# A change to a kernel

A Trainium2 kernel in Tile. Each change is traced through the code before it is run; then its result is given, and at the end why.

## The inputs

From the reference program:

~~~python
D_MODEL = 1024
BATCH = 1
SEQ = 512
DEPTH = 1
CHUNK = 64
Q_BLOCK = 128
PLE_DIM = 256
EPS = 1e-6
NEG_INF = -1e30
MLA_HEADS = 8
MLA_Q_RANK = 256
MLA_KV_RANK = 128
MLA_NOPE = 64
MLA_ROPE = 32
MLA_QK = MLA_NOPE + MLA_ROPE
MLA_V = 64
ROPE_THETA = 10000.0
DIFF_HEADS = 4
DIFF_QK = 64
DIFF_V = 2 * DIFF_QK
MIX_WIDTH = MLA_HEADS * MLA_V + DIFF_HEADS * DIFF_V
NUM_BUCKETS = 32
MAX_DISTANCE = 1024
D_FF = 2816
CONV_WIDTH = 3
OFF_Q_LAT = 0
OFF_KV_LAT = OFF_Q_LAT + MLA_Q_RANK
OFF_K_ROPE = OFF_KV_LAT + MLA_KV_RANK
OFF_DIFF_Q = OFF_K_ROPE + MLA_ROPE
OFF_DIFF_K = OFF_DIFF_Q + DIFF_HEADS * 2 * DIFF_QK
OFF_DIFF_V = OFF_DIFF_K + DIFF_HEADS * 2 * DIFF_QK
IN_COLS = OFF_DIFF_V + DIFF_HEADS * DIFF_V
kernel_name = 'hybrid_mla_diffattn_convffn_ple'
~~~

The reference program's inputs, by name, type and shape:

~~~text
x: float32 [1, 512, 1024]
p: float32 [1, 1, 512, 256]
attn_norm_g: float32 [1, 1024]
w_in: float32 [1, 1024, 1952]
q_lat_norm_g: float32 [1, 256]
w_uq: float32 [1, 256, 768]
kv_lat_norm_g: float32 [1, 128]
w_ukv: float32 [1, 128, 1024]
mla_q_norm_g: float32 [1, 96]
mla_k_norm_g: float32 [1, 96]
diff_q_norm_g: float32 [1, 64]
diff_k_norm_g: float32 [1, 64]
lambda_q1: float32 [1, 64]
lambda_k1: float32 [1, 64]
lambda_q2: float32 [1, 64]
lambda_k2: float32 [1, 64]
diff_out_norm_g: float32 [1, 128]
rel_bias: float32 [32, 4]
w_out: float32 [1, 1024, 1024]
ffn_norm_g: float32 [1, 1024]
w_gate: float32 [1, 1024, 2816]
w_up: float32 [1, 1024, 2816]
conv_w: float32 [1, 3, 2816]
conv_b: float32 [1, 2816]
w_down: float32 [1, 2816, 1024]
ple_norm_g: float32 [1, 1024]
w_ple_gate: float32 [1, 1024, 1024]
w_ple_proj: float32 [1, 256, 1024]
~~~

## The kernel

This version passes the check below.

~~~python
import math
from contextlib import ExitStack
import numpy as np
import concourse.bass as bass
import concourse.tile as tile
from concourse import mybir
from concourse._compat import with_exitstack
from concourse.masks import make_identity
F32 = mybir.dt.float32
F32R = mybir.dt.float32r
I32 = mybir.dt.int32
AF = mybir.ActivationFunctionType
ALU = mybir.AluOpType
AX = mybir.AxisListType
PS = bass.MemoryType.PSUM
DR = bass.MemoryType.DRAM
P = 128
T = 512
NT = 4
D = 1024
NK = D // P
EPS = 1e-6
MASK = 1e30
H = 8
QK = 96
DH = 4
F = 2816
NF = F // P
LAM0 = 0.8 - 0.6 * math.exp(-0.3 * 0)
NR = 640
C_ATT = 0
C_QL = C_ATT + 8
C_KVL = C_QL + 2
C_GQ = C_KVL + 1
C_GK = C_GQ + 1
C_DGQ = C_GK + 1
C_DGK = C_DGQ + 1
C_OUT = C_DGK + 1
C_CW = C_OUT + 1
C_CB = C_CW + 3 * NF
C_FFN = C_CB + NF
C_PLE = C_FFN + NK
NCOL = C_PLE + NK
OUT = (D, T)
DOWN_GROUPS = (6, 6, 6, 4)
FILL_LAT = 5
FILL_LAT2 = 3
FILL_UP = 0
FILL_QK = 4
FILL_MLA7 = (0, 0, 0, 0)
FILL_MLA = (1, 1, 1, 2)
FILL_DIFF = ((1, 1, 1, 2),) * 2 + ((1, 1, 2, 2),) * 2
PM = 5
NW = 5
WARM = 14
def _f32(ap):
    return ap.bitcast(F32)
@with_exitstack
def hybrid_block(ctx: ExitStack, tc: tile.TileContext, a: dict, out: bass.AP):
    nc = tc.nc
    V, S, G, TE = nc.vector, nc.scalar, nc.gpsimd, nc.tensor
    ctx.enter_context(tc.manual_schedule(engines={mybir.EngineType.PE}))
    sb = ctx.enter_context(tc.tile_pool(name="sb", bufs=1))
    sm = ctx.enter_context(tc.tile_pool(name="sm", bufs=2))
    pp_ = ctx.enter_context(tc.tile_pool(name="ps", bufs=1, space=PS))
    dram = ctx.enter_context(tc.tile_pool(name="scr", bufs=1, space=DR))
    def bank(tag, name):
        return pp_.tile([P, 512], F32, tag=tag, bufs={"acc": 2, "lg": 3, "tp": 2, "ob": 1}[tag], name=name)
    def tt(name, dtype=F32):
        return sb.tile([P, T], dtype, tag="tt", bufs=16, name=name)
    def sq_tile(name):
        return sb.tile([P, D], F32, tag="sq", bufs=2, name=name)
    def pm_tile(name):
        return sb.tile([P, T], F32, tag="pm", bufs=PM, name=name)
    def pt_tile(name):
        return sb.tile([P, T], F32, tag="pt", bufs=2, name=name)
    def xn_tile(name):
        return sb.tile([P, D], F32, tag="xn", bufs=4, name=name)
    def kv_tile(name, dtype=F32):
        return sb.tile([P, NT, H, 160], dtype, tag="kv", name=name)
    def th_tile(name):
        return sb.tile([P, T], F32R, tag="th", bufs=8, name=name), sb.tile([P, T], F32R, tag="tl", bufs=8, name=name + "l")
    def small(name, shape):
        return sb.tile(shape, F32, name=name)
    def load_raw(src, n, name):
        raw = sb.tile([P, 1024], F32, tag="raw", bufs=3, name=f"raw_{name}")
        nc.sync.dma_start(raw[:, :n], src)
        return raw
    def load_w(src, n, name, eng=None):
        raw = load_raw(src, n, name)
        hi = sb.tile([P, 1024], F32R, tag="hi", bufs=NW, name=f"hi_{name}")
        lo = sb.tile([P, 1024], F32R, tag="lo", bufs=NW, name=f"lo_{name}")
        S.copy(hi[:, :n], raw[:, :n])
        (eng or V).tensor_tensor(lo[:, :n], raw[:, :n], _f32(hi[:, :n]), op=ALU.subtract)
        return hi, lo
    def mm3(ps, blocks, first=True, last=True):
        n = len(blocks)
        for i, (xh, xl, wh, wl) in enumerate(blocks):
            TE.matmul(ps, xh, wh, start=first and i == 0, stop=False)
            TE.matmul(ps, xh, wl, start=False, stop=False)
            TE.matmul(ps, xl, wh, start=False, stop=last and i == n - 1)
    def rsqrt(y, m, n, gt=None):
        V.tensor_scalar(y.bitcast(I32), m.bitcast(I32), -0.5, 0x5F3759DF, op0=ALU.mult, op1=ALU.add)
        if n == 1:
            t = sm.tile([P, 1], F32, tag="rs_1", name="rs_1")
            for c in (3.0, 12.0, 768.0):
                V.tensor_scalar(t, y, y, m, op0=ALU.mult, op1=ALU.mult)
                V.scalar_tensor_tensor(y, t, -c, y, op0=ALU.add, op1=ALU.mult)
            V.tensor_scalar(y, y, -1.0 / 8192, None, op0=ALU.mult)
            return
        g, t = gt or (sm.tile([P, 64], F32, tag=f"rs_{i}", name=f"rs_{i}")[:, :n] for i in "gt")
        V.tensor_tensor(g, y, m, op=ALU.mult)
        for i in range(3):
            V.scalar_tensor_tensor(t, g, -0.5, y, op0=ALU.mult, op1=ALU.mult)
            V.scalar_tensor_tensor(y, t, 1.5, y, op0=ALU.add, op1=ALU.mult)
            if i < 2:
                V.scalar_tensor_tensor(g, t, 1.5, g, op0=ALU.add, op1=ALU.mult)
    def rms(y, ss, n, width, m=None, gt=None):
        m = sm.tile([P, 64], F32, tag="rs_m", name="rs_m")[:, :n] if m is None else m
        V.tensor_scalar(m, ss, 1.0 / width, EPS, op0=ALU.mult, op1=ALU.add)
        rsqrt(y, m, n, gt)
    def sumsq(x, out_, ss):
        V.tensor_tensor_reduce(out=out_, in0=x, in1=x, scale=1.0, scalar=0.0, op0=ALU.mult, op1=ALU.add, accum_out=ss)
    def split(h_, l_, src, col=None):
        if col is None:
            S.copy(h_, src)
            V.tensor_tensor(l_, src, _f32(h_), op=ALU.subtract)
        else:
            S.activation(h_, src, AF.Identity, scale=col)
            V.scalar_tensor_tensor(l_, src, col, _f32(h_), op0=ALU.mult, op1=ALU.subtract)
    tsl = [slice(t * P, (t + 1) * P) for t in range(NT)]
    ones, warm = small("ones", [P, P]), small("warm", [P, 1])
    V.memset(ones, 1.0)
    S.activation(warm, ones[:, :1], AF.Exp)
    wps = bank("ob", "warm")
    for i in range(WARM):
        TE.matmul(wps[:, :P], ones, ones, start=True, stop=True)
    cols = small("cols", [P, NCOL])
    nc.sync.dma_start(cols, a["cols"])
    xh, xl, wa = [], [], []
    for kq in range(4):
        raw = xn_tile(f"xT{kq}")
        wr = sb.tile([P, 1024], F32, tag="raw", bufs=3, name=f"raw_a{kq}")
        wh, wl = (sb.tile([P, 1024], F32R, tag=i, bufs=NW, name=f"{i}_a{kq}") for i in ("hi", "lo"))
        wa.append((wh, wl))
        if kq:
            nc.sync.dma_start(raw.rearrange("p (k t) -> p k t", t=T), a["xT"][2 * kq * P:(2 * kq + 2) * P, :].rearrange("(k p) t -> p k t", p=P))
            nc.sync.dma_start(wr[:, :832], a["w_a"][kq])
        for j in range(2):
            k = 2 * kq + j
            xs, ws = raw[:, j * T:j * T + T], slice(416 * j, 416 * j + 416)
            if kq == 0:
                nc.sync.dma_start(xs, a["xT"][k * P:(k + 1) * P, :])
                nc.sync.dma_start(wr[:, ws], a["w_a"][kq][:, ws])
            h_, l_ = th_tile(f"xh{k}")
            split(h_, l_, xs, cols[:, C_ATT + k:C_ATT + k + 1])
            xh.append(h_)
            xl.append(l_)
            if kq == 0:
                split(wh[:, ws], wl[:, ws], wr[:, ws])
        if kq:
            split(wh[:, :832], wl[:, :832], wr[:, :832])
    ident = small("ident", [P, P])
    make_identity(nc, ident)
    def xblocks(k0, k1, t, wh, wl, n):
        return [
            (xh[k][:, tsl[t]], xl[k][:, tsl[t]], wh[:, (k - k0) * n:(k - k0 + 1) * n], wl[:, (k - k0) * n:(k - k0 + 1) * n])
            for k in range(k0, k1)
        ]
    zps = [bank("acc" if t < 2 else "lg", f"zA{t}") for t in range(NT)]
    for kq in range(4):
        for t in range(NT):
            mm3(zps[t][:, :416], xblocks(2 * kq, 2 * kq + 2, t, *wa[kq], 416), kq == 0, kq == 3)
    ssx, rx = small("ssx", [P, NT]), small("rx", [P, NT])
    xq = kv_tile("xq").rearrange("p t h d -> p t (h d)")
    for t in range(NT):
        nc.sync.dma_start(xq[:, t, :D], a["x"][tsl[t], :])
        if t % 2:
            sumsq(xq[:, t, :D], xq[:, t, :D], ssx[:, t:t + 1])
        else:
            S.activation(xq[:, t, :D], xq[:, t, :D], AF.Square, accum_out=ssx[:, t:t + 1])
    rms(rx, ssx, NT, D)
    ssl, sskr, rl = small("ssl", [P, NT, 2]), small("sskr", [P, NT]), small("rl", [P, NT, 2])
    za = []
    for t in range(NT):
        z_ = tt(f"za{t}")[:, :416]
        S.activation(z_, zps[t][:, :416], AF.Identity, scale=rx[:, t:t + 1])
        za.append(z_)
        for c0, c1, ss in ((0, 256, ssl[:, t, 0:1]), (256, 384, ssl[:, t, 1:2]), (384, 416, sskr[:, t:t + 1])):
            sumsq(z_[:, c0:c1], pt_tile("jk")[:, :c1 - c0], ss)
    V.tensor_scalar(ssl[:, :, 0], ssl[:, :, 0], 0.5, None, op0=ALU.mult)
    rms(rl.rearrange("p t c -> p (t c)"), ssl.rearrange("p t c -> p (t c)"), 2 * NT, 128)
    for t in range(NT):
        V.tensor_scalar(za[t][:, :256], za[t][:, :256], rl[:, t, 0:1], None, op0=ALU.mult)
        V.tensor_scalar(za[t][:, 256:384], za[t][:, 256:384], rl[:, t, 1:2], None, op0=ALU.mult)
    zd = [[], [], []]
    ssd, rd = small("ssd", [P, 2, NT, 8]), small("rd", [P, 2, NT, 8])
    zw = [load_w(a["w_d"][0, kq], 1024, f"d0{kq}") for kq in range(2)]
    wuq, wukv = [[], []], []
    for k in range(2):
        raw = load_raw(a["w_uq"][k], 768, f"uq{k}")
        for c in range(2):
            h_, l_ = tt(f"uqh{k}{c}", F32R)[:, :384], tt(f"uql{k}{c}", F32R)[:, :384]
            split(h_, l_, raw[:, 384 * c:384 * c + 384])
            wuq[c].append((h_, l_))
    raw = load_raw(a["w_ukv"], 1024, "ukv")
    for c in range(2):
        h_, l_ = tt(f"ukvh{c}", F32R), tt(f"ukvl{c}", F32R)
        split(h_, l_, raw[:, 512 * c:512 * c + 512])
        wukv.append((h_, l_))
    def zd_out(c, t, ps):
        z_ = tt(f"zd{c}{t}")
        S.activation(z_, ps, AF.Identity, scale=rx[:, t:t + 1])
        zd[c].append(z_)
        if c < 2:
            sq = sq_tile("sq")[:, :T]
            G.tensor_tensor(sq, z_, z_, op=ALU.mult)
            V.reduce_sum(ssd[:, c, t, :], sq.rearrange("p (m d) -> p m d", d=64), axis=AX.X)
    def zd_norm(c):
        rms(rd[:, c].rearrange("p t m -> p (t m)"), ssd[:, c].rearrange("p t m -> p (t m)"), 8 * NT, 64)
        for t in range(NT):
            zv = zd[c][t].rearrange("p (m d) -> p m d", d=64)
            V.tensor_tensor(zv, zv, rd[:, c, t, :].unsqueeze(2).broadcast_to([P, 8, 64]), op=ALU.mult)
    def zd_units():
        for c in range(3):
            if c == 0:
                ps = [bank("acc" if t < 2 else "lg", f"zd{c}{t}") for t in range(NT)]
                for kq in range(4):
                    w = zw[kq] if kq < 2 else load_w(a["w_d"][c, kq], 1024, f"d{c}{kq}")
                    for t in range(NT):
                        mm3(ps[t], xblocks(2 * kq, 2 * kq + 2, t, *w, 512), kq == 0, kq == 3)
                        if kq == 3:
                            zd_out(c, t, ps[t])
                        yield
            else:
                ws = [load_w(a["w_d"][c, kq], 1024, f"d{c}{kq}", G) for kq in range(4)]
                for t in range(NT):
                    ps = bank("acc", f"zd{c}{t}")
                    for kq in range(4):
                        mm3(ps, xblocks(2 * kq, 2 * kq + 2, t, *ws[kq], 512), kq == 0, kq == 3)
                        if kq == 3:
                            zd_out(c, t, ps)
                        yield
            if c < 2:
                zd_norm(c)
    fill = [zd_units()]
    def pump(n=1):
        for _ in range(n):
            while fill:
                try:
                    next(fill[0])
                    break
                except StopIteration:
                    fill.pop(0)
    pump(FILL_LAT)
    st_ = sb.tile([P, NK, T], F32R, tag="st", name="st")
    st = [st_[:, i] for i in range(NK)]
    lat = []
    for b in range(3):
        ps = bank(("tp", "ob", "tp")[b], f"latT{b}")
        for t in range(NT):
            TE.transpose(ps[:, tsl[t]], za[t][:, b * P:(b + 1) * P], ident)
        split(st[2 * b], st[2 * b + 1], ps, cols[:, C_QL + b:C_QL + b + 1])
        lat.append((st[2 * b], st[2 * b + 1]))
    pump(FILL_LAT2)
    rows = small("rows", [P, 320])
    nc.scalar.dma_start(rows, a["rows"].partition_broadcast(P))
    rtab = small("rtab", [P, NT, 2, 16])
    nc.scalar.dma_start(rtab, a["rope"])
    rc, rs = {}, {}
    for i, w in enumerate(("k", "q")):
        g1 = rows[:, 32 - 32 * i:48 - 32 * i].unsqueeze(1).broadcast_to([P, NT, 16])
        g2 = rows[:, 48 - 32 * i:64 - 32 * i].unsqueeze(1).broadcast_to([P, NT, 16])
        c_, s_ = small(f"rc_{w}", [P, NT, 32]), small(f"rs_{w}", [P, NT, 32])
        G.tensor_tensor(c_[:, :, :16], rtab[:, :, 0, :], g1, op=ALU.mult)
        G.tensor_tensor(c_[:, :, 16:], rtab[:, :, 0, :], g2, op=ALU.mult)
        G.tensor_tensor(s_[:, :, :16], rtab[:, :, 1, :], g2, op=ALU.mult)
        G.tensor_scalar(s_[:, :, :16], s_[:, :, :16], -1.0, None, op0=ALU.mult)
        G.tensor_tensor(s_[:, :, 16:], rtab[:, :, 1, :], g1, op=ALU.mult)
        rc[w], rs[w] = c_, s_
    kr = []
    for t in range(NT):
        kr_ = small(f"kr{t}", [P, 32])
        tmp = sm.tile([P, 32], F32, tag="krt", name="krt")
        zr = za[t][:, 384:416]
        G.tensor_tensor(kr_, zr, rc["k"][:, t, :], op=ALU.mult)
        G.tensor_tensor(tmp[:, :16], zr[:, 16:], rs["k"][:, t, :16], op=ALU.mult)
        G.tensor_tensor(tmp[:, 16:], zr[:, :16], rs["k"][:, t, 16:], op=ALU.mult)
        G.tensor_tensor(kr_, kr_, tmp, op=ALU.add)
        kr.append(kr_)
    qcol = small("qcol", [P, 1])
    V.memset(qcol, QK ** -0.5)
    V.scalar_tensor_tensor(qcol[:64], cols[:64, C_GQ:C_GQ + 1], QK ** -0.5, cols[:64, C_GK:C_GK + 1], op0=ALU.mult, op1=ALU.mult)
    dcol = small("dcol", [P, 1])
    V.scalar_tensor_tensor(dcol, cols[:, C_DGQ:C_DGQ + 1], -(64 ** -0.5), cols[:, C_DGK:C_DGK + 1], op0=ALU.mult, op1=ALU.mult)
    ocol = small("ocol", [P, 1])
    V.tensor_scalar(ocol, cols[:, C_OUT:C_OUT + 1], 1.0 - LAM0, None, op0=ALU.mult)
    qn, kv = [], []
    kvb = kv_tile("kvb")
    ssq, rq = small("ssq", [P, 2, NT, H]), small("rq", [P, 2, NT, H])
    bc = lambda x, n: x.unsqueeze(1).broadcast_to([P, H, n])
    bl = lambda x, n: x.unsqueeze(2).broadcast_to([P, H, n])
    for t in range(NT):
        q_ = xn_tile(f"qn{t}")[:, :H * QK].rearrange("p (h d) -> p h d", d=QK)
        sq = sq_tile("sqq")[:, :H * QK].rearrange("p (h d) -> p h d", d=QK)
        for c in range(2):
            hs = slice(4 * c, 4 * c + 4)
            ps = bank("tp", f"uq{t}{c}")
            mm3(ps[:, :384], [(lat[k][0][:, tsl[t]], lat[k][1][:, tsl[t]], *wuq[c][k]) for k in range(2)])
            pv = ps[:, :384].rearrange("p (h d) -> p h d", d=QK)
            S.copy(q_[:, hs, :], pv)
            S.activation(sq[:, hs, :], pv, AF.Square)
        V.reduce_sum(ssq[:, 0, t], sq, axis=AX.X)
        rt = pm_tile("rt").rearrange("p (i h d) -> p i h d", i=2, d=32)
        tc_, ts_ = rt[:, 0], rt[:, 1]
        G.tensor_tensor(tc_, q_[:, :, 64:], bc(rc["q"][:, t, :], 32), op=ALU.mult)
        V.tensor_tensor(ts_[:, :, :16], q_[:, :, 80:], bc(rs["q"][:, t, :16], 16), op=ALU.mult)
        V.tensor_tensor(ts_[:, :, 16:], q_[:, :, 64:80], bc(rs["q"][:, t, 16:], 16), op=ALU.mult)
        G.tensor_tensor(q_[:, :, 64:], tc_, ts_, op=ALU.add)
        rms(rq[:, 0, t], ssq[:, 0, t], H, QK)
        V.tensor_tensor(q_, q_, bl(rq[:, 0, t], QK), op=ALU.mult)
        qn.append(q_)
        pump(FILL_UP)
    for t in range(NT):
        kv_ = kvb[:, t]
        sqk = sq_tile("sqk")[:, :H * 64].rearrange("p (h d) -> p h d", d=64)
        for c in range(2):
            hs = slice(4 * c, 4 * c + 4)
            ps = bank(("lg", "ob")[c], f"ukv{t}{c}")
            mm3(ps, [(lat[2][0][:, tsl[t]], lat[2][1][:, tsl[t]], *wukv[c])])
            pv = ps.rearrange("p (h d) -> p h d", d=P)
            S.activation(sqk[:, hs, :], pv[:, :, :64], AF.Square)
            S.copy(kv_[:, hs, :64], pv[:, :, :64])
            S.copy(kv_[:, hs, 96:], pv[:, :, 64:])
        V.reduce_sum(ssq[:, 1, t], sqk, axis=AX.X)
        V.tensor_scalar(ssq[:, 1, t], ssq[:, 1, t], sskr[:, t:t + 1], None, op0=ALU.add)
        rms(rq[:, 1, t], ssq[:, 1, t], H, QK)
        G.tensor_tensor(kv_[:, :, 64:96], bc(kr[t], 32), bl(rq[:, 1, t], 32), op=ALU.mult)
        (V if t > 1 else G).tensor_tensor(kv_[:, :, :64], kv_[:, :, :64], bl(rq[:, 1, t], 64), op=ALU.mult)
        kv.append(kv_)
        pump(FILL_UP)
    lt, ld, nlam = small("lt", [P, 64]), small("ld", [P, 2]), small("nlam", [P, 1])
    for i in range(2):
        V.tensor_tensor(lt, rows[:, 64 + 128 * i:128 + 128 * i], rows[:, 128 + 128 * i:192 + 128 * i], op=ALU.mult)
        V.reduce_sum(ld[:, i:i + 1], lt, axis=AX.X)
    S.activation(ld, ld, AF.Exp)
    V.tensor_tensor(nlam, ld[:, 1:2], ld[:, 0:1], op=ALU.subtract)
    V.tensor_scalar(nlam, nlam, -LAM0, None, op0=ALU.add)
    pump(FILL_QK)
    QT = []
    mq, mk = pm_tile("mq"), pm_tile("mk")
    nc.sync.dma_start(mq[QK:100, :], a["maskq"])
    nc.sync.dma_start(mk[QK:100, :], a["maskk"])
    for i in range(2):
        qh_, kh_, ql_, kl_ = st[4 * i], st[4 * i + 1], st[4 * i + 2], st[4 * i + 3]
        V.tensor_copy(qh_[QK:100, :], mq[QK:100, :])
        V.tensor_copy(kh_[QK:100, :], mk[QK:100, :])
        QT.append((qh_, ql_, kh_, kl_))
    def probs_T(pm, t, name, on_act):
        ps = bank("tp", f"pT{name}")
        n = (t + 1) * P
        for j in range(t + 1):
            TE.transpose(ps[:, tsl[j]], pm[:, tsl[j]], ident)
        pt = pt_tile("pt")
        if on_act:
            S.copy(pt[:, :n], ps[:, :n])
        else:
            V.tensor_copy(pt[:, :n], ps[:, :n])
        return pt
    def mla_q(h):
        qh_, ql_, kh_, kl_ = QT[h % 2]
        ps = bank("tp", f"qT{h}")
        for t in range(NT):
            TE.transpose(ps[:QK, tsl[t]], qn[t][:, h, :], ident)
        split(qh_[:QK], ql_[:QK], ps[:QK], qcol[:QK])
    def mla_k(h):
        qh_, ql_, kh_, kl_ = QT[h % 2]
        ps = bank("tp", f"kT{h}")
        for t in range(NT):
            TE.transpose(ps[:QK, tsl[t]], kv[t][:, h, :QK], ident)
        split(kh_[:QK], kl_[:QK], ps[:QK])
    mla, ymn = {}, []
    def mla_logits(h, t):
        qh_, ql_, kh_, kl_ = QT[h % 2]
        n = (t + 1) * P
        if h % 2 == 0 and t == 0:
            mla["ssum", h // 2] = sm.tile([P, NT, 2], F32, tag="ssum", name="ssum")
        ps = bank("lg", f"ml{h}{t}")
        TE.matmul(ps[:, :n], qh_[:100, tsl[t]], kh_[:100, :n], start=True, stop=False)
        TE.matmul(ps[:, :n], qh_[:QK, tsl[t]], kl_[:QK, :n], start=False, stop=False)
        TE.matmul(ps[:, :n], ql_[:QK, tsl[t]], kh_[:QK, :n], start=False, stop=True)
        nm = sm.tile([P, 1], F32, tag="nm", bufs=4, name="nm")
        V.reduce_max(nm, ps[:, :n], axis=AX.X, negate=True)
        pm = pm_tile("pm")
        S.activation(pm[:, :n], ps[:, :n], AF.Exp, bias=nm, accum_out=mla["ssum", h // 2][:, t, h % 2:h % 2 + 1])
        mla["pm", h, t] = pm
    def mla_pv(h, t):
        hp, c = divmod(h, 2)
        if c == 0 and t == 0:
            mla["po"] = bank("ob", f"mo{hp}")
        po, pt = mla["po"], mla.pop(("pt", h, t))
        w = slice(t * P + 64 * c, t * P + 64 * c + 64)
        for j in range(t + 1):
            TE.matmul(po[:, w], pt[:, tsl[j]], kv[j][:, h, 96:], start=j == 0, stop=j == t)
        if c == 1 and t == NT - 1:
            rcp = sm.tile([P, NT, 2], F32, tag="rcp", name="rcp")
            V.reciprocal(rcp, mla["ssum", hp])
            yn = tt(f"ym{hp}")
            V.tensor_tensor(yn.rearrange("p (t d) -> p t d", d=64), po.rearrange("p (t d) -> p t d", d=64), rcp.rearrange("p t c -> p (t c)").unsqueeze(2).broadcast_to([P, 8, 64]), op=ALU.mult)
            ymn.append(yn)
    strips = []
    def bias_strip():
        oh = sq_tile("oh")[:32, :NR]
        nc.sync.dma_start(oh, a["onehot"])
        tab = small("tab", [32, DH])
        nc.sync.dma_start(tab, a["rel_bias"])
        vec1 = dram.tile([DH, NR], F32, name="vec1")
        vec2 = dram.tile([P, DH, NR], F32, name="vec2")
        vb = sq_tile("vb")[:DH, :NR]
        for c0, c1 in ((0, 512), (512, NR)):
            ps = bank("tp", "vec")
            TE.matmul(ps[:DH, :c1 - c0], tab, oh[:, c0:c1], start=True, stop=True)
            V.tensor_scalar(vb[:, c0:c1], ps[:DH, :c1 - c0], -1.0, None, op0=ALU.mult)
        nc.gpsimd.dma_start(vec1, vb)
        nc.gpsimd.dma_start(vec2, vec1.partition_broadcast(P))
        strip = sb.tile([P, DH, T], F32, tag="strip", name="strip")
        skew = bass.AP(vec2.tensor, vec2.offset + 127, [[DH * NR - 1, P], [NR, DH], [1, T]])
        nc.gpsimd.dma_start(strip, skew)
        V.memset(strip[:64, :, 448:], MASK)
        strips.append(strip)
    yh, yl = [None] * 8, [None] * 8
    def y_split(i, src, col, tag):
        ps = bank(tag, f"yT{i}")
        for t in range(NT):
            TE.transpose(ps[:, tsl[t]], src[:, tsl[t]], ident)
        yh[i], yl[i] = th_tile(f"yh{i}")
        split(yh[i], yl[i], ps, col)
    def wo_blocks(k0, k1, b, w):
        c = [slice((k % 4) * 256 + (b % 2) * P, (k % 4) * 256 + (b % 2) * P + P) for k in range(k0, k1)]
        return [(w[0][:, c[i]], w[1][:, c[i]], yh[k0 + i], yl[k0 + i]) for i in range(k1 - k0)]
    def xb(b):
        return x_sb[b // 2][:, (b % 2) * T:(b % 2) * T + T]
    def add_x(b, ps):
        V.tensor_tensor(xb(b), xb(b), ps, op=ALU.add)
    wo2 = {}
    def wo_w(kq, dq, eng=None):
        return load_w(a["w_out"][kq, dq], 1024, f"o{kq}{dq}", eng)
    def wo_units(kq, dqs, nk):
        for dq in dqs:
            w = wo_w(kq, dq, G)
            if kq:
                wo2[dq] = w
            for b in (2 * dq, 2 * dq + 1):
                ps = bank("acc", f"o{kq}{b}")
                for k in range(0, nk, 2):
                    mm3(ps, wo_blocks(4 * kq + k, 4 * kq + k + 2, b, w), k == 0, k == nk - 2)
                    if k == nk - 2:
                        add_x(b, ps)
                    yield
    df = {}
    def diff_T(h, c):
        ps = bank("tp", f"d{c}T{h}")
        for t in range(NT):
            TE.transpose(ps[:, tsl[t]], zd[c][t][:, h * P:(h + 1) * P], ident)
        h_, l_ = st[4 * (h % 2) + 2 * c], st[4 * (h % 2) + 2 * c + 1]
        split(h_, l_, ps, dcol if c == 0 else None)
        df["qk", h, c] = (h_, l_)
    def diff_logits(h, t):
        n = (t + 1) * P
        if t == 0:
            df["s0", h] = sm.tile([P, NT], F32, tag="s0", name="s0")
        s0 = df["s0", h][:, t:t + 1]
        (qh_, ql_), (kh_, kl_) = df["qk", h, 0], df["qk", h, 1]
        pms, s1 = [], sm.tile([P, 1], F32, tag="s1", bufs=4, name="s1")
        for m in range(2):
            r = slice(64 * m, 64 * m + 64)
            ps = bank("lg", f"dl{h}{t}{m}")
            mm3(ps[:, :n], [(qh_[r, tsl[t]], ql_[r, tsl[t]], kh_[r, :n], kl_[r, :n])])
            pm = pm_tile("pmd")
            nm = sm.tile([P, 1], F32, tag="nm", bufs=4, name="nmd")
            V.tensor_tensor_reduce(out=pm[:, :n], in0=ps[:, :n], in1=strips[0][:, h, T - n:], scale=1.0, scalar=3e38, op0=ALU.add, op1=ALU.min, accum_out=nm)
            S.activation(pm[:, :n], pm[:, :n], AF.Exp, bias=nm, scale=-1.0, accum_out=s0 if m == 0 else s1)
            pms.append(pm)
        cf = sm.tile([P, 1], F32, tag="cf", bufs=4, name="cf")
        V.reciprocal(cf, s1)
        V.scalar_tensor_tensor(cf, cf, nlam, s0, op0=ALU.mult, op1=ALU.mult)
        V.scalar_tensor_tensor(pms[0][:, :n], pms[1][:, :n], cf, pms[0][:, :n], op0=ALU.mult, op1=ALU.add)
        df["pm", h, t] = pms[0]
    def diff_pv(h, t):
        if t == 0:
            df["po"] = bank("ob", f"do{h}")
        po, pt = df["po"], df.pop(("pt", h, t))
        for j in range(t + 1):
            TE.matmul(po[:, tsl[t]], pt[:, tsl[j]], zd[2][j][:, h * P:(h + 1) * P], start=j == 0, stop=j == t)
        if t < NT - 1:
            return
        s0 = df["s0", h]
        yn = tt(f"yd{h}")
        sq = sq_tile("sqo")[:, :T]
        S.activation(sq, po, AF.Square)
        S.copy(yn, po)
        sso = sm.tile([P, NT], F32, tag="sso", name="sso")
        V.reduce_sum(sso, sq.rearrange("p (t d) -> p t d", d=P), axis=AX.X)
        mo, ro = sm.tile([P, NT], F32, tag="mo", name="mo"), sm.tile([P, NT], F32, tag="ro", name="ro")
        V.scalar_tensor_tensor(mo, s0, EPS, s0, op0=ALU.mult, op1=ALU.mult)
        V.scalar_tensor_tensor(mo, sso, 1.0 / P, mo, op0=ALU.mult, op1=ALU.add)
        rsqrt(ro, mo, NT)
        yv = yn.rearrange("p (t d) -> p t d", d=P)
        V.tensor_tensor(yv, yv, ro.unsqueeze(2).broadcast_to([P, NT, P]), op=ALU.mult)
        df["y", h] = yn
    dslots = [(h, t) for h in range(DH) for t in range(NT)]
    x_sb = []
    def load_x():
        for i in range(4):
            x_sb.append(xn_tile(f"x{i}"))
            nc.sync.dma_start(x_sb[i].rearrange("p (k t) -> p k t", t=T), a["xT"][2 * i * P:(2 * i + 2) * P, :].rearrange("(k p) t -> p k t", p=P))
    last_mla = [
        lambda: diff_T(0, 0),
        lambda: diff_T(0, 1),
        lambda: (y_split(0, ymn[0], None, "acc"), y_split(1, ymn[1], None, "acc"), load_x()),
        lambda: y_split(2, ymn[2], None, "acc"),
    ]
    slots = [(h, t) for h in range(H) for t in range(NT)]
    mla_q(0)
    pump()
    mla_k(0)
    pump()
    mla_logits(0, 0)
    for i, (h, t) in enumerate(slots):
        if i + 1 < len(slots):
            mla_logits(*slots[i + 1])
        if h + 1 < H and t < 2:
            (mla_q, mla_k)[t](h + 1)
        pump(FILL_MLA[t] if h < H - 1 else FILL_MLA7[t])
        if i == 6:
            bias_strip()
        if h == H - 1:
            if t == 0:
                pump(100)
                fill.append(wo_units(0, range(4), 4))
            last_mla[t]()
        mla["pt", h, t] = probs_T(mla.pop(("pm", h, t)), t, f"m{h}{t}", t % 2)
        if i:
            mla_pv(*slots[i - 1])
    diff_logits(0, 0)
    mla_pv(*slots[-1])
    diff_logits(0, 1)
    pump()
    y_split(3, ymn[3], None, "tp")
    for i, (h, t) in enumerate(dslots):
        if i + 2 < len(dslots):
            diff_logits(*dslots[i + 2])
        if h + 1 < DH and t < 2:
            diff_T(h + 1, t)
        pump(FILL_DIFF[h][t])
        df["pt", h, t] = probs_T(df.pop(("pm", h, t)), t, f"d{h}{t}", True)
        if i:
            diff_pv(*dslots[i - 1])
        if h and t == 3:
            y_split(4 + h - 1, df["y", h - 1], ocol, "tp")
            if h == 2:
                fill.append(wo_units(1, range(2), 2))
    pump()
    diff_pv(*dslots[-1])
    pump(100)
    for dq in (2, 3):
        wo2[dq] = wo_w(1, dq)
    early = {}
    for b in range(5):
        early[b] = bank("acc" if b < 2 else "lg", f"o3{b}")
        mm3(early[b], wo_blocks(6 if b < 4 else 4, 7, b, wo2[b // 2]), True, False)
    y_split(7, df["y", 3], ocol, "tp")
    early[5] = bank("tp", "o35")
    mm3(early[5], wo_blocks(4, 7, 5, wo2[2]), True, False)
    def wo_last(b):
        if b in early:
            ps = early[b]
            mm3(ps, wo_blocks(7, 8, b, wo2[b // 2]), False, True)
        else:
            ps = bank("acc", f"o3{b}")
            mm3(ps, wo_blocks(4, 8, b, wo2[b // 2]), True, True)
        add_x(b, ps)
    nrm = {}
    def norm_in(b, hh, hl, c):
        split(hh[:, b], hl[:, b], xb(b), cols[:, c + b:c + b + 1])
        if b == 0:
            nrm["ss"] = sq_tile("ss")[:, :T]
            S.activation(nrm["ss"], xb(b), AF.Square)
        else:
            sq = pt_tile("nsq")
            S.activation(sq, xb(b), AF.Square)
            (G if b % 2 else V).tensor_tensor(nrm["ss"], nrm["ss"], sq, op=ALU.add)
    def norm_r():
        ps = bank("ob", "nr")
        TE.matmul(ps, ones, nrm["ss"], start=True, stop=True)
        r, m, g, t = (w_[:, i] for w_ in [sb.tile([P, DH, T], F32, tag="strip", name="nr")] for i in range(4))
        rms(r, ps, T, D, m, (g, t))
        return r
    h2h = sb.tile([P, NK, T], F32R, tag="st", name="h2h")
    h2l = kv_tile("h2l", F32R).rearrange("p t h d -> p (t h d)")[:, :NK * T].rearrange("p (k t) -> p k t", t=T)
    ah, al = {}, {}
    def gu_w(f):
        return [load_w(a[w][f], 1024, f"{w[2]}{f}", G if f < 2 else V) for w in ("w_gate", "w_up")]
    def gu_mm(w, ps):
        mm3(ps, [(w[0][:, tsl_k[k]], w[1][:, tsl_k[k]], h2h[:, k], h2l[:, k]) for k in range(NK)])
    tsl_k = [slice(k * P, (k + 1) * P) for k in range(NK)]
    def gu_post(f, pg_, pu):
        gr, cv = pm_tile("gr"), pm_tile("cv")
        cw = [cols[:, C_CW + j * NF + f:C_CW + j * NF + f + 1] for j in range(3)]
        V.tensor_tensor(gr, pg_, nrm["r"], op=ALU.mult)
        S.activation(cv, gr, AF.Identity, bias=cols[:, C_CB + f:C_CB + f + 1], scale=cw[2])
        V.scalar_tensor_tensor(cv[:, 1:], gr[:, :T - 1], cw[1], cv[:, 1:], op0=ALU.mult, op1=ALU.add)
        V.scalar_tensor_tensor(cv[:, 2:], gr[:, :T - 2], cw[0], cv[:, 2:], op0=ALU.mult, op1=ALU.add)
        S.activation(cv, cv, AF.Silu)
        G.tensor_tensor(cv, cv, nrm["r"], op=ALU.mult)
        V.tensor_tensor(cv, cv, pu, op=ALU.mult)
        ah[f], al[f] = th_tile(f"ah{f}") if f % 2 else (tt(f"ah{f}", F32R), tt(f"al{f}", F32R))
        split(ah[f], al[f], cv)
    def gu_full(f):
        wg, wu = gu_w(f)
        pg_, pu = bank("acc", f"g{f}"), bank("lg", f"u{f}")
        gu_mm(wg, pg_)
        gu_mm(wu, pu)
        if f == 0:
            nrm["r"] = norm_r()
        gu_post(f, pg_, pu)
    def down_w(f0, nf, dh):
        return [load_w(a["w_down"][f0 // 2 + i, dh], 1024, f"dn{f0}{dh}{i}") for i in range(nf // 2)]
    def down(f0, nf, b, ws):
        ps = bank("tp", f"dn{f0}{b}")
        c = [slice((i % 2) * 512 + (b % 4) * P, (i % 2) * 512 + (b % 4) * P + P) for i in range(2)]
        mm3(ps, [(ws[i // 2][0][:, c[i % 2]], ws[i // 2][1][:, c[i % 2]], ah[f0 + i], al[f0 + i]) for i in range(nf)])
        add_x(b, ps)
    def down_all(f0, nf, dh):
        ws = down_w(f0, nf, dh)
        for b in range(4):
            down(f0, nf, 4 * dh + b, ws)
    for b in range(NK):
        wo_last(b)
        norm_in(b, h2h, h2l, C_FFN)
    groups, f0 = [], 0
    for nf in DOWN_GROUPS:
        groups.append((f0, nf))
        f0 += nf
    done = 0
    for gi, (f0, nf) in enumerate(groups[:-1]):
        while done <= f0 + nf:
            gu_full(done)
            done += 1
        down_all(f0, nf, 0)
        if gi + 2 < len(groups):
            down_all(f0, nf, 1)
    while done < NF:
        gu_full(done)
        done += 1
    down_all(*groups[-2], 1)
    praw = load_raw(a["pT"], 1024, "p")
    ptw = [th_tile(f"pt{k}") for k in range(2)]
    for k in range(2):
        split(*ptw[k], praw[:, k * T:k * T + T])
    h3h = sb.tile([P, NK, T], F32R, tag="st", name="h3h")
    h3l = kv_tile("h3l", F32R).rearrange("p t h d -> p (t h d)")[:, :NK * T].rearrange("p (k t) -> p k t", t=T)
    for dh in range(2):
        ws = down_w(*groups[-1], dh)
        for b in range(4 * dh, 4 * dh + 4):
            down(*groups[-1], b, ws)
            norm_in(b, h3h, h3l, C_PLE)
    def ple_w(dh):
        wpp = load_w(a["w_pp"][dh], 1024, f"pp{dh}", G)
        return wpp, [load_w(a["w_pg"][kq, dh], 1024, f"pg{kq}{dh}") for kq in range(4)]
    def ple(b, w, c0=0, c1=T, first=False):
        wpp, ws = w
        n, d = c1 - c0, (b % 4) * P
        ps = bank("acc", f"pg{b}")
        b_ = []
        for k in range(NK):
            c = slice((k % 2) * 512 + d, (k % 2) * 512 + d + P)
            b_.append((ws[k // 2][0][:, c], ws[k // 2][1][:, c], h3h[:, k, c0:c1], h3l[:, k, c0:c1]))
        mm3(ps[:, :n], b_)
        if first:
            nrm["r"] = norm_r()
        pp = bank("lg", f"pp{b}")
        mm3(pp[:, :n], [(wpp[0][:, k * 512 + d:k * 512 + d + P], wpp[1][:, k * 512 + d:k * 512 + d + P], ptw[k][0][:, c0:c1], ptw[k][1][:, c0:c1]) for k in range(2)])
        sg, ot = pm_tile("sg")[:, :n], pm_tile("ot")[:, :n]
        V.tensor_tensor(sg, ps[:, :n], nrm["r"][:, c0:c1], op=ALU.mult)
        S.activation(sg, sg, AF.Sigmoid)
        V.tensor_tensor(sg, sg, pp[:, :n], op=ALU.mult)
        V.tensor_tensor(ot, xb(b)[:, c0:c1], sg, op=ALU.add)
        nc.sync.dma_start(out[b * P:(b + 1) * P, c0:c1], ot)
    for dh in range(2):
        w = ple_w(dh)
        for b in range(4 * dh, 4 * dh + 4):
            if b < NK - 1:
                ple(b, w, first=b == 0)
    ple(NK - 1, w, 0, 256)
    ple(NK - 1, w, 256, 512)
def _bucket(rel):
    import jax.numpy as jnp
    nb = 16
    n = np.abs(rel)
    nf = jnp.maximum(jnp.asarray(n, jnp.int32), 1).astype(jnp.float32)
    large = 8 + (jnp.log(nf / 8) / math.log(1024 / 8) * 8).astype(jnp.int32)
    large = np.minimum(np.asarray(large), nb - 1)
    return (rel > 0) * nb + np.where(n < 8, n, large)
def _constants():
    half = 16
    inv = (np.float32(10000.0) ** (-np.arange(half, dtype=np.float32) / np.float32(half))).astype(np.float32)
    ang = np.arange(T, dtype=np.float32)[:, None] * inv[None, :]
    tab = np.stack([np.cos(ang), np.sin(ang)], 1).astype(np.float32)
    rope = np.ascontiguousarray(tab.reshape(NT, P, 2, half).transpose(1, 0, 2, 3))
    rel = np.arange(NR) - 511
    onehot = np.zeros((32, NR), np.float32)
    onehot[_bucket(rel), np.arange(NR)] = 1.0
    maskq = np.zeros((NT, T), np.float32)
    maskk = np.zeros((NT, T), np.float32)
    for t in range(NT):
        maskq[t, t * P:t * P + 64] = 1.0
        maskk[t, t * P + 64:(t + 1) * P] = -MASK
    return {"rope": rope, "onehot": onehot, "maskq": maskq, "maskk": maskk}
def _tiles(w, kb, n):
    K, N = w.shape
    v = w.reshape(K // P // kb, kb, P, N // n, n).transpose(0, 3, 2, 1, 4)
    return np.ascontiguousarray(v.reshape(K // P // kb, N // n, P, kb * n))
def arrays(i):
    g = lambda n: np.asarray(i[n])[0]
    r = {}
    x = np.asarray(i["x"])[0]
    r["x"] = np.ascontiguousarray(x)
    r["xT"] = np.ascontiguousarray(x.T)
    r["pT"] = np.ascontiguousarray(np.asarray(i["p"])[0, 0].T.reshape(2, P, T).transpose(1, 0, 2).reshape(P, 2 * T))
    w = g("w_in")
    r["w_a"] = _tiles(w[:, :416], 2, 416)[:, 0]
    r["w_d"] = np.ascontiguousarray(_tiles(w[:, 416:], 2, 512).transpose(1, 0, 2, 3))
    r["w_uq"] = np.ascontiguousarray(g("w_uq").reshape(2, P, 768))
    r["w_ukv"] = np.ascontiguousarray(g("w_ukv"))
    r["w_out"] = _tiles(g("w_out"), 4, 256)
    r["w_gate"] = _tiles(g("w_gate"), 8, P)[0]
    r["w_up"] = _tiles(g("w_up"), 8, P)[0]
    r["w_down"] = _tiles(g("w_down"), 2, 512)
    r["w_pg"] = _tiles(g("w_ple_gate"), 2, 512)
    r["w_pp"] = _tiles(g("w_ple_proj"), 2, 512)[0]
    cols = np.zeros((P, NCOL), np.float32)
    cols[:, C_ATT:C_ATT + 8] = g("attn_norm_g").reshape(8, P).T
    cols[:, C_QL:C_QL + 2] = g("q_lat_norm_g").reshape(2, P).T
    cols[:, C_KVL] = g("kv_lat_norm_g")
    cols[:64, C_GQ] = g("mla_q_norm_g")[:64]
    cols[:64, C_GK] = g("mla_k_norm_g")[:64]
    for m in range(2):
        cols[64 * m:64 * m + 64, C_DGQ] = g("diff_q_norm_g")
        cols[64 * m:64 * m + 64, C_DGK] = g("diff_k_norm_g")
    cols[:, C_OUT] = g("diff_out_norm_g")
    for j in range(3):
        cols[:, C_CW + j * NF:C_CW + (j + 1) * NF] = g("conv_w")[j].reshape(NF, P).T
    cols[:, C_CB:C_CB + NF] = g("conv_b").reshape(NF, P).T
    cols[:, C_FFN:C_FFN + NK] = g("ffn_norm_g").reshape(NK, P).T
    cols[:, C_PLE:C_PLE + NK] = g("ple_norm_g").reshape(NK, P).T
    r["cols"] = cols
    r["rows"] = np.concatenate([g("mla_q_norm_g")[64:], g("mla_k_norm_g")[64:], g("lambda_q1"), g("lambda_k1"), g("lambda_q2"), g("lambda_k2")])
    r["rel_bias"] = np.ascontiguousarray(np.asarray(i["rel_bias"]))
    r.update(_constants())
    return r
def kernel(**inputs):
    import concourse.bacc as _bacc
    from concourse.bass_utils import run_bass_kernel_spmd as _run
    nc = _bacc.Bacc("TRN2", target_bir_lowering=False, num_devices=1)
    arrs = arrays(inputs)
    aps = {k: nc.dram_tensor(f"in_{k}", v.shape, mybir.dt.from_np(v.dtype), kind="ExternalInput").ap() for k, v in arrs.items()}
    out = nc.dram_tensor("out_0", OUT, F32, kind="ExternalOutput").ap()
    with tile.TileContext(nc) as tc:
        hybrid_block(tc, aps, out)
    r = _run(nc, [{f"in_{k}": v for k, v in arrs.items()}], core_ids=[0])
    return np.ascontiguousarray(r.results[0]["out_0"].T)[None]
~~~

## The check

Each version is built for the chip and then run in the instruction-level simulator with its race detector on. The run must end, and the outputs must be finite and agree with the reference within bounds. A version can fail by a data race, a semaphore race, a deadlock, NaN or inf, wrong values, a read of memory that it has not written, or a refusal by the build. The simulator fills memory that was never written with NaN and refuses most reads of bytes that still belong to an earlier tile. Tile gives a tile its slot at its first write; tiles of one tag take their slots in the order in which the code first writes them, while other ready work may be reordered; a deadlock over slots is found when the kernel is built. The race detector takes semaphore waits and drains, with what follows from them, as order. Queue order serves between TensorE's matmuls and transposes, except in the row-tile case below; on another engine it does not order a compute instruction's write after an earlier compute instruction's read, whatever the distance. It also counts as data races, when nothing orders them, two engines on one PSUM bank and 32-partition quadrant, reads included; two matmuls from different row tiles of one tiling mode into one bank and quadrant; and two Pool instructions in which different Q7 cores both read or both write the same 16 partitions, the cores being counted from each operand's start partition. A wait on an engine's compute instruction covers its earlier compute instructions. Most reads of SBUF or PSUM bytes last written under another tensor's name are refused, padding included.

## Change 1, to the kernel above

~~~diff
--- before.py
+++ after.py
@@ -51,7 +51,7 @@
 FILL_MLA = (1, 1, 1, 2)
 FILL_DIFF = ((1, 1, 1, 2),) * 2 + ((1, 1, 2, 2),) * 2
 PM = 5
-NW = 5
+NW = 4
 WARM = 14
 def _f32(ap):
     return ap.bitcast(F32)
~~~

### Trace

1. The diff has one hunk: `NW = 5` becomes `NW = 4`. `NW` is the `bufs` value of pool tags `hi` and `lo`, in `load_w` and in the `wh, wl` pair of the first `kq` loop. Each slot is a [128, 1024] 4-byte tile, 4096 bytes per partition. No PSUM bank, shape, index or hand-written semaphore changes.

2. Space: each tag loses one slot, so SBUF use falls by 8192 bytes per partition. Both places that name the tags read the same `NW`, so no tag gets two slot counts. This closes.

3. First phase: are more than four pairs live? `wa` holds pairs kq=0..3, which is exactly four. Next come `d00` and `d01` from `zw`. `d00` needs the slot of `wa[0]`, whose last reader is the kq=0, t=3 `mm3` into `zps[3]`. That precedes every zd matmul on the PE, which keeps program order through `manual_schedule`. The wait ends. The `zps` matmuls need only the four `wa` pairs, so nothing circles back.

4. `zd_units`, c=0: `d02` and `d03` are loaded inside the kq loop, and at most four pairs are live. For c=1, `ws` takes four pairs at once. They need the slots of d00..d03, whose last matmuls all come before the first c=1 matmul. For c=2 the four new pairs replace those of c=1 in the same way. Four slots suffice with no look-ahead.

5. `wo_units(0, range(4), 4)` holds one pair per dq. Its start follows `pump(100)`, which has drained the zd generator. `wo_units(1, range(2), 2)` leaves `wo2[0]` and `wo2[1]` live until `wo_last`. After the second `pump(100)`, `wo2[2]` and `wo2[3]` are loaded, giving four live pairs. Does any load fall between them and `wo_last`? The lines there are `bank`, `mm3`, `y_split`, `add_x` and `norm_in`, and none takes `hi` or `lo`. The count is four of four, so it closes.

6. FFN: `gu_w` takes two pairs and both are consumed by `gu_mm` before the next f. The pairs for f=0 take slots of `wo2` tiles whose last readers are earlier on the PE. For a middle trip such as f=9, the two previous pairs and the two new ones make four. `down_w` takes 6/2 = 3 pairs for the large groups, and 4/2 = 2 for the last. Three live pairs plus one still draining fit. This closes.

7. PLE: how many pairs does `ple_w(0)` need together? `wpp = load_w(a["w_pp"][dh], ...)` writes first. Then `[load_w(a["w_pg"][kq, dh], ...) for kq in range(4)]` writes pg0, pg1, pg2 and pg3. That is 1 + 4 = 5 pairs. Once all earlier down pairs are freed, wpp, pg0, pg1 and pg2 fill the four slots of `hi`, and pg3 is the fifth.

8. Which of those four could free a slot before pg3 is written? In `ple(0)`, `for k in range(NK)` builds blocks with `ws[k // 2]`, so k=6 and 7 read pg3. pg0 is read again by `ple(1)`, `ple(2)` and `ple(3)`, all after the k=6 matmul of `ple(0)` in PE order. The same holds for pg1 and pg2. wpp is read by `mm3(pp[:, :n], ...)`, which follows that matmul too, and last in `ple(3)`.

9. The circle is therefore complete. The `S.copy` that first writes pg3's `hi` needs a released slot. Every release waits on a PE reader placed after the k=6 matmul. That matmul waits for pg3.

10. Could reordering on other engines avoid it? Tiles of one tag are first written in code order, so pg3 cannot pass wpp, and the PE order is fixed. Even if pg3 could go ahead, `ple(0)` alone reads all five pairs and then `ple(1)` reads them all again, so four slots never hold the set. `lo` has the same count. Freed slots from `down_w(*groups[-1], 1)` are already counted among the four.

11. Weighing: phases up to the down projection fit in four slots, two of them exactly. The `ple_w(0)` set needs five. This cycle is on every schedule and lies in slot allocation, which is settled while the kernel is built, so no race or value question is reached before it. The forecast is a slot deadlock at pg3 of the first PLE half.

Verdict before the run: it deadlocks (chance of passing: 2 in 100).

### Result

The version deadlocked.

~~~text
DeadlockException: Deadlock detected!
Tile hi_pg30_5373 (needed by I-5375, InstTensorCopy from kernel.py::93) is waiting for a slot of tag 'hi' of pool 'sb' (bufs=4); all of that tag's slots are held by hi_pg00_5355, hi_pg10_5361, hi_pg20_5367, hi_pp0_5349.
Tile raw_pg11_5559 (needed by I-5560, InstDMACopy from kernel.py::87) is waiting for a slot of tag 'raw' of pool 'sb' (bufs=3); all of that tag's slots are held by raw_pg01_5553, raw_pg30_5371, raw_pp1_5547.
If the tiles on a line above must be live at the same time, raise bufs= for their tag or give some of them another tag.
  line 769, in kernel: with tile.TileContext(nc) as tc:
~~~

## Trying a fix

Steps 7 to 9 found this fault: `hi_pg30_5373` waits while pp0, pg00, pg10 and pg20 hold all four `hi` slots. The `raw` line, with pg11 waiting behind pp1, pg01 and pg30, is its backlog. Moving `wpp` off the pair tags leaves four pairs.

~~~diff
--- before.py
+++ after.py
@@ -667,5 +667,9 @@
             norm_in(b, h3h, h3l, C_PLE)
     def ple_w(dh):
-        wpp = load_w(a["w_pp"][dh], 1024, f"pp{dh}", G)
+        raw, wpp = load_raw(a["w_pp"][dh], 1024, f"pp{dh}"), []
+        for k in range(2):
+            h_, l_ = tt(f"pph{dh}{k}", F32R), tt(f"ppl{dh}{k}", F32R)
+            split(h_, l_, raw[:, k * T:k * T + T])
+            wpp.append((h_, l_))
         return wpp, [load_w(a["w_pg"][kq, dh], 1024, f"pg{kq}{dh}") for kq in range(4)]
     def ple(b, w, c0=0, c1=T, first=False):
@@ -681,5 +685,5 @@
             nrm["r"] = norm_r()
         pp = bank("lg", f"pp{b}")
-        mm3(pp[:, :n], [(wpp[0][:, k * 512 + d:k * 512 + d + P], wpp[1][:, k * 512 + d:k * 512 + d + P], ptw[k][0][:, c0:c1], ptw[k][1][:, c0:c1]) for k in range(2)])
+        mm3(pp[:, :n], [(wpp[k][0][:, d:d + P], wpp[k][1][:, d:d + P], ptw[k][0][:, c0:c1], ptw[k][1][:, c0:c1]) for k in range(2)])
         sg, ot = pm_tile("sg")[:, :n], pm_tile("ot")[:, :n]
         V.tensor_tensor(sg, ps[:, :n], nrm["r"][:, c0:c1], op=ALU.mult)
~~~

Only pg0 to pg3 now need `hi` and `lo`: four of four. Each half of `wpp` takes four `tt` tiles. Up to ten even-f `ah`/`al` tiles from the last two groups may still be live, so the first half makes at most 14 of 16, and older ones are freed by earlier matmuls. The second half waits only on those matmuls or `ple(3)`. SBUF does not grow and the values are the same. A slip in an earlier exact-fit phase is the remaining risk. Chance of passing: 93 in 100.

The patched version passed the check.

The run confirms that four slots hold the four `w_pg` pairs and that no second fault was hidden; the patched version was not run on a chip. The patch cures the fault for the check, keeps `NW = 4` and adds no tag. It gives up the Pool engine for the subtraction of `wpp`, which `split` puts on the Vector engine, and takes four `tt` slots per half.

## Why change 1 failed

The deciding rule is that, once every slot of a tag is held, the first write of a new tile waits for a slot that is released only after the last use of an older tile. That a tile takes its slot at its first write comes from the account of Tile's slots under "The check", and the number of slots from the `bufs` count in the code. Before the change `NW = 5` gave each tag one slot for every tile of the set, so the last pair of a half could be written before its first consumer ran.

On a chip. The build stops while the instructions are being ordered, so no program exists and nothing reaches a chip.

The trace in hindsight. Steps 7 to 9 decided it, and the first line of the message names the holders and the waiting tile that they gave.

Step 11 is false where it says "two of them exactly". The trace's own earlier steps count four of four in more phases: the `wa` pairs, the zd sets for c=1 and c=2, the four `wo2` pairs, and the gate/up pairs of two successive f.

The pass of the patched version, which still has `NW = 4`, bears out steps 3 to 6: the phases before PLE fit in four slots. The `raw` line was not foreseen.

To carry over. When a `bufs` count shared by several phases is lowered, count for each phase the tiles of that tag written before any of them can be released. Where the count exceeds `bufs`, check whether every release waits, directly or through the order of an engine, on an instruction that needs a tile still without a slot. Here the set that decides is one `wpp` plus four `w_pg`.
